# A change to a kernel

A Trainium2 kernel in raw Bass. Each change is traced through the code before it is run; then its result is given, and at the end why.

## The inputs

From the reference program:

~~~python
D_MODEL = 1024
BATCH = 1
SEQ = 1024
DEPTH = 1
DEC_BATCH = 8
DEC_SEQ = 1
PAST_LEN = 2048
PAGE_SIZE = 128
MIX_W = D_MODEL
ATTN_W = MIX_W // 2
POOL_W = MIX_W - ATTN_W
HEAD_DIM = 64
N_HEADS = ATTN_W // (2 * HEAD_DIM)
V_DIM = 2 * HEAD_DIM
IN_COLS = 3 * ATTN_W + POOL_W
POOL_WINDOWS = (2, 4, 8, 16)
N_POOL_GROUPS = len(POOL_WINDOWS)
POOL_GW = POOL_W // N_POOL_GROUPS
POOL_BUF = max(POOL_WINDOWS) - 1
ROPE_THETA = 10000.0
Q_BLOCK = 128
N_EXPERTS = 64
TOP_K = 8
N_EXPERT_GROUPS = 8
TOPK_GROUPS = 4
EXPERT_DIM = 256
SHARED_DIM = 256
ROUTED_SCALE = 2.5
MOE_BLOCK = 128
EPS = 1e-6
kernel_name = "hybrid_diffattn_pool_moe_step"
~~~

The reference program's inputs, by name, type and shape:

~~~text
x_prompt: float32 [1, 1024, 1024]
x_sample: float32 [8, 1, 1024]
c_prompt: float32 [1, 1024]
c_sample: float32 [8, 1024]
cache_k: float32 [1, 160, 128, 4, 128]
cache_v: float32 [1, 160, 128, 4, 128]
state_pool: float32 [1, 8, 15, 512]
page_table: int32 [8, 16]
ada_w: float32 [1, 1024, 6144]
ada_b: float32 [1, 6144]
pre_mix_g: float32 [1, 1024]
post_mix_g: float32 [1, 1024]
pre_ffn_g: float32 [1, 1024]
post_ffn_g: float32 [1, 1024]
w_in: float32 [1, 1024, 2048]
w_out: float32 [1, 1024, 1024]
lambda_q1: float32 [1, 64]
lambda_k1: float32 [1, 64]
lambda_q2: float32 [1, 64]
lambda_k2: float32 [1, 64]
subln_g: float32 [1, 128]
pool_w: float32 [1, 4, 128, 128]
pool_scale: float32 [1, 512]
router_w: float32 [1, 1024, 64]
router_bias: float32 [1, 64]
expert_w_gate: float32 [1, 64, 1024, 256]
expert_w_up: float32 [1, 64, 1024, 256]
expert_w_down: float32 [1, 64, 256, 1024]
shared_w_gate: float32 [1, 1024, 256]
shared_w_up: float32 [1, 1024, 256]
shared_w_down: float32 [1, 256, 1024]
~~~

## The kernel

This version passes the check below. Parts that the changes do not touch are left out, as marked.

~~~python
import math
from contextlib import ExitStack, contextmanager
import numpy as np
import concourse.bass as bass
from concourse import mybir
F32 = mybir.dt.float32
F32R = mybir.dt.float32r
I32 = mybir.dt.int32
U32 = mybir.dt.uint32
ALU = mybir.AluOpType
ACT = mybir.ActivationFunctionType
AX_X = mybir.AxisListType.X
RED = bass.bass_isa.ReduceOp
P = 128
# ... lines 15 to 31 left out
TOPK = 8
# ... lines 33 to 40 left out
PAIRS = NE // 2
MAIN = 3 * PAIRS
OVER = NTOK * TOPK // P
NBLK = MAIN + OVER
# ... lines 45 to 48 left out
NWIN = 3
MODS = 6
CAPS = [224] * 4 + [208] * 8 + [192] * 8 + [176] * 8 + [160] * 4 + [P] * PAIRS
def constants():
# ... lines 53 to 92 left out
    put("iota_p", np.tile(np.arange(NBLK), (P, 1)))
# ... lines 94 to 133 left out
def build(nc, ins, outs):
# ... lines 135 to 140 left out
    with ctx:
        ctx.enter_context(nc.allow_non_contiguous_dma(reason="small tables"))
        base = nc.sbuf_base + (-nc.sbuf_base) % 64
        def place(name, kb, shape, dt=F32):
            return nc.alloc_sbuf_tensor_at(name, shape, dt, offset=base + int(kb * 1024))
# ... lines 146 to 157 left out
        ps = ctx.enter_context(nc.psum_tensor("ps", [P, 8, 512], F32))
# ... lines 159 to 177 left out
        def c(name, rows=P):
# ... lines 179 to 265 left out
        with nc.Block() as block:
            @block.sync
            def _(sp):
# ... lines 269 to 285 left out
                def load_keys(first, end):
                    for p in range(first, min(end, NS * NPG)):
# ... lines 288 to 293 left out
                        keys, = addressed(sp, ck[bass.ds(page, 1)].rearrange("o p d -> p (o d)"))
# ... lines 295 to 374 left out
            def _(act):
# ... lines 376 to 384 left out
                def hT_copy(n, rows):
# ... lines 386 to 388 left out
                    act.activation((hT if n else hTs)[:, :, :], ps[:, 0:2, :].rearrange("p b (k t) -> p (b k) t", t=P)[:, :, 0:rows],
                                   ACT.Copy).then_inc(hT_here, 1)
                def z_v(n):
# ... lines 392 to 396 left out
                    act.activation(zb[n % 2][:, :], ps[:, 4, :], ACT.Copy).then_inc(z_here, 1)
                    act.wait_ge(v_proj, n)
                    act.activation(v_all[:, n - 1, :], ps[:, 5, :], ACT.Copy).then_inc(v_here, 1)
                def dT_copy(n, rows):
                    act.wait_ge(pool_mm, n + 1)
                    wait(act, y_mm, n)
                    act.activation(dT[:, :, 0:rows], ps[:, 6, :].rearrange("p (g t) -> p g t", t=P)[:, :, 0:rows],
                                   ACT.Copy).then_inc(dT_here, 1)
                def ada_copy(n, bank):
# ... lines 406 to 411 left out
                    act.activation(ae[:, n % 2, :], ps[0:AROWS, bank, 0:P], ACT.Copy).then_inc(ada_here, 1)
                def qkT_copy(n):
                    act.wait_ge(qk_tr, n)
                    wait(act, qT_out, 16 * (n - 1))
                    act.activation(qTs[:, :, :], ps[:, 0, :].rearrange("p (h t) -> p h t", t=P), ACT.Copy, scale=HD ** -0.5)
                    act.activation(kT[:, :, (n - 1) * P:n * P], ps[:, 1, :].rearrange("p (h t) -> p h t", t=P),
                                   ACT.Copy).then_inc(qkT_here, 1)
# ... lines 419 to 436 left out
                act.activation(cT[:, :, 0:NS + 1], ps[:, 0, 0:KC * (NS + 1)].rearrange("p (k n) -> p k n", k=KC),
                               ACT.Copy).then_inc(cT_here, 1)
# ... lines 439 to 443 left out
                for m in (A1, B1):
                    act.activation(mods[:, m, :], ps[:, 2 * m:2 * m + 2, :].rearrange("p b n -> p (b n)"), ACT.Copy
# ... lines 446 to 450 left out
                act.activation(samp[:, :, :], ps[0:32 * 3 + NS, 7, :].rearrange("p (a c) -> p a c", c=P), ACT.Copy
# ... lines 452 to 825 left out
        with nc.Block() as block:
            @block.sync
            def _(sp):
# ... lines 829 to 852 left out
                def load_values(p):
                    page = sp.value_load(tbl[0:1, p:p + 1], min_val=0, max_val=cache_v.shape[1] - 1)
                    vals, = addressed(sp, cv[bass.ds(page, 1)].rearrange("o p d -> p (o d)"))
# ... lines 856 to 950 left out
            def _(act):
# ... lines 952 to 960 left out
                def turned(s):
# ... lines 962 to 965 left out
                    act.activation(wtsT[s % 2][:, 0:i + 1, :], ps[:, 4:6, :].rearrange("p b (k t) -> p (b k) t", t=P)[:, 0:i + 1],
                                   ACT.Copy).then_inc(wt_here, 1)
# ... lines 968 to 973 left out
                def root_o(i):
                    act.wait_ge(o_sq, NH * i + NH)
                    act.activation(so[:, NH:2 * NH], so[:, 0:NH], ACT.Sqrt, bias=c("eps"), scale=1.0 / P).then_inc(o_root, 1)
                def root_m(i):
                    act.wait_ge(m_bias, i + 1)
                    act.activation(s3[:, 3:4], s3[:, 0:1], ACT.Sqrt, bias=s3[:, 2:3], scale=1.0 / D).then_inc(m_root, 1)
                def root_x(i):
                    act.wait_ge(x_bias, i + 1)
                    act.activation(s3[:, 7:8], s3[:, 4:5], ACT.Sqrt, bias=s3[:, 6:7], scale=1.0 / D).then_inc(x_root, 1)
                def round_pooled(i):
# ... lines 984 to 986 left out
                    act.activation(mix_hi[:, NH:, :], mixp[:, :, :], ACT.Copy).then_inc(hi_pool, 1)
                def round_attended(i):
                    act.wait_ge(oT_tr, i + 1)
                    act.activation(mix_hi[:, 0:NH, :], ps[:, 4, :].rearrange("p (h t) -> p h t", t=P), ACT.Copy,
                                   scale=subln[:, 0:1]).then_inc(hi_att, 1)
                def evict_m(i, half):
# ... lines 993 to 996 left out
                    act.activation(m_sb[:, cols], ps[:, 7, :], ACT.Copy).then_inc(m_here, 1)
# ... lines 998 to 1011 left out
                def evict_h2T(i, half, bank):
# ... lines 1013 to 1016 left out
                    act.activation(h2T[:, 4 * half:4 * half + 4, :], ps[:, bank, :].rearrange("p (k t) -> p k t", t=P), ACT.Copy
                                   ).then_inc(h2T_here, 1)
                def logits(i):
                    act.wait_ge(r_mm, i + 1)
                    act.activation(lg[:, i + 1, :], ps[:, 7, 0:NE], ACT.Copy).then_inc(lg_here, 1)
                def decoded(seq):
# ... lines 1023 to 1025 left out
                    act.activation(dec[:, :], ps[0:VROWS, 5 - 2 * (seq % 2), :], ACT.Copy).then_inc(dec_here, 1)
                    act.wait_ge(dec_here, seq + 1)
                    act.dma_start(dec_d[seq, 0:VROWS, :], dec[:, :]).then_inc(dec_out, 16)
                def evict_mS(half):
                    act.wait_ge(mS_mm, half + 1)
                    act.activation(mS[:, 512 * half:512 * half + 512], ps[0:NS, 7, :], ACT.Copy).then_inc(mS_here, 1)
                exponentials(0)
                for s in range(NI):
# ... lines 1034 to 1051 left out
                    if s < W_STEPS:
                        for c8 in (2 * s, 2 * s + 1):
                            act.wait_ge(w_here[c8 // 4], 16)
                            act.activation(w_hi[:, c8, :], w_raw[:, c8, :], ACT.Copy).then_inc(w_hi_made, 1)
                    for seq in closed_in(s):
                        decoded(seq)
                    if k == 0 and i >= 1:
# ... lines 1059 to 1063 left out
                        if i == 7:
                            act.wait_ge(samp_sq, 2)
                            act.activation(sS[0:NS, 3:4], sS[0:NS, 2:3], ACT.Sqrt, bias=c("eps", NS), scale=1.0 / D
                                           ).then_inc(samp_root, 1)
                    if s == 18:
                        act.wait_ge(samp_sq, 1)
                        act.activation(sS[:, 1:2], sS[:, 0:1], ACT.Sqrt, bias=c("eps", NS * NH), scale=1.0 / P).then_inc(samp_root, 1)
# ... lines 1071 to 1080 left out
                    if s == 20:
                        act.wait_ge(mpS_in, 16)
                        act.wait_ge(od_here, 1)
                        act.activation(msh[:, :, :], msr[:, :, :], ACT.Copy).then_inc(msh_made, 1)
# ... lines 1085 to 1089 left out
                act.activation(sS[0:NS, 5:6], sS[0:NS, 4:5], ACT.Sqrt, bias=c("eps", NS), scale=1.0 / D).then_inc(samp_root, 1)
# ... lines 1091 to 1106 left out
                act.activation(h2Ts[:, :, :], ps[:, 5, 0:KC * NS].rearrange("p (k t) -> p k t", t=NS), ACT.Copy).then_inc(h2S_here, 1)
# ... lines 1108 to 1110 left out
                act.activation(lg[0:NS, 0, :], ps[0:NS, 6, 0:NE], ACT.Copy).then_inc(lgS_here, 1)
# ... lines 1112 to 1475 left out
        T9 = NT + 1
# ... lines 1477 to 1487 left out
        top = place("top", 197.25, [P, T9, TOPK])
        dst_k = place("dst_k", 197.75, [P, T9, TOPK])
        wsum = place("wsum", 199.25, [P, 2, T9])
        dst_f = place("dst_f", 199.5, [P, T9 * TOPK])
        dst_i = place("dst_i", 199.8125, [P, T9 * TOPK], I32)
        rows_of = place("rows_of", 187, [P, 3, NE])
        ex = place("ex", 200.75, [NE, 16])
        key_r = place("key_r", 201, [NE, NE])
        cmp_e = place("cmp_e", 201.25, [NE, NE])
        cols_of = place("cols_of", 188, [NE, 3, NE])
        perm = place("perm", 189, [NE, NE])
        over_c = place("over_c", 189.25, [NE, NE])
        sums = place("sums", 154, [P, T9, NE])
        sums_made = sem("sums_made")
        tots = place("tots", 136, [P, T9, NE])
        blk_t = place("blk_t", 202, [P, T9 * TOPK], I32)
# ... lines 1504 to 1511 stand in the diff
        gu5_sb = [place(f"gu5_sb{j}", 190 + 2 * j, [P, 2 * F]) for j in range(2)]
        h5 = [place(f"h5_{j}", 203 + j, [P, F]) for j in range(2)]
        hT5 = [place(f"hT5_{j}", 139 + j, [P, FC, P]) for j in range(2)]
        zeros = place("zeros", 141, [P, D])
        tokb = place("tokb", 205, [P, NBLK], I32)
        raw_gu = [place(f"raw_gu{j}", 41 + 24 * ((j + 1) % RAWS), [P, 2, KC * F]) for j in range(RAWS)]
        raw_dn = [place(f"raw_dn{j}", 57 + 24 * ((j + 1) % RAWS), [P, FC, D]) for j in range(RAWS)]
        gu_in = [sem(f"gu_in{j}", keep=True) for j in range(RAWS)]
        dn_in = [sem(f"dn_in{j}", keep=True) for j in range(RAWS)]
        def rank_of(n):
            return n // 2 if n % 2 == 0 else NE - 1 - n // 2
        def load_gate_up(sp, n):
            e = sp.value_load(tbl[0:1, rank_of(n):rank_of(n) + 1], min_val=0, max_val=NE - 1)
            for h, w in enumerate((ew_gate, ew_up)):
                w_from, = addressed(sp, w[0][bass.ds(e, 1)].rearrange("o (p k) f -> p (o k f)", k=KC))
                sp.dma_start(raw_gu[n % RAWS][:, h, :], w_from).then_inc(gu_in[n % RAWS], 16)
            return e
        def load_down(sp, n, e):
            w_from, = addressed(sp, ew_down[0][bass.ds(e, 1)].rearrange("o (c p) n -> p (o c) n", p=P))
# ... lines 1531 to 1534 left out
        oh_p_made, oh_b_made, oh_b_ids, tok_mm = sem("oh_p_made"), sem("oh_b_made"), sem("oh_b_ids"), sem("tok_mm")
        wd_made, wsum_made, wd_scaled, wd_out = sem("wd_made"), sem("wsum_made"), sem("wd_scaled"), sem("wd_out")
        hx_in = [sem(f"hx_in{j}") for j in range(2)]
        y5_out = [sem(f"y5_out{j}") for j in range(2)]
        gu5, gu5_here, sg5_here, g5_made, h5_made, h5_tr, hT5_here, dn5, y5_here = (
            sem("gu5"), sem("gu5_here"), sem("sg5_here"), sem("g5_made"), sem("h5_made"), sem("h5_tr"), sem("hT5_here"), sem("dn5"), sem("y5_here"))
# ... lines 1541 to 1544 left out
        def route_sp(sp):
# ... lines 1546 to 1554 left out
            for t in range(T9):
                at_row, rows = rows_at(t)
                sp.dma_start(acc_d[1][at_row:at_row + rows, :], zeros[0:rows, :]).then_inc(zeros_out, 16)
                if t >= NWIN:
                    sp.dma_start(acc_d[0][at_row:at_row + rows, :], zeros[0:rows, :]).then_inc(zeros_out, 16)
            for t in range(2, NWIN):
# ... lines 1561 to 1569 left out
            sp.wait_ge(zeros_out, 16 * (2 * T9 - NWIN))
        def route_pool(pool):
# ... lines 1572 to 1590 left out
            for t in range(2, NWIN):
                products(t)
        def route_act(act):
            def gated(t):
# ... lines 1595 to 1598 left out
                act.activation(gu5_sb[t % 2][0:rows, :], ps[0:rows, 4 + t % 2, :], ACT.Copy).then_inc(gu5_here, 1)
                act.wait_ge(gu5_here, t + 1)
                act.activation(sg5[t % 2][0:rows, :], gu5_sb[t % 2][0:rows, 0:F], ACT.Sigmoid).then_inc(sg5_here, 1)
            def turned(t):
                _, rows = rows_at(t)
                act.wait_ge(h5_tr, t + 1)
                if t >= 2:
                    act.wait_ge(dn5, t - 1)
                act.activation(hT5[t % 2][:, :, 0:rows], ps[:, 4 + t % 2, 0:F].rearrange("p (c t) -> p c t", c=FC)[:, :, 0:rows],
                               ACT.Copy).then_inc(hT5_here, 1)
            def evict(t):
                at_row, rows = rows_at(t)
                act.wait_ge(dn5, t + 1)
                if t >= 2:
                    act.wait_ge(y5_out[t % 2], 16 * (t // 2))
                act.activation(y5[t % 2][0:rows, :], ps[0:rows, 6:8, :].rearrange("p b n -> p (b n)"), ACT.Copy
                               ).then_inc(y5_here, 1)
                act.wait_ge(y5_here, t + 1)
# ... lines 1617 to 1636 stand in the diff
                _, rows = rows_at(t)
                pe.wait_ge(hx_in[t % 2], 16 * (t // 2) + 16)
                if t >= 2:
                    pe.wait_ge(hT5_here, t - 1)
                for k in range(KC):
                    last = pe.matmul(ps[0:rows, 4 + t % 2, :].rearrange("p (a f) -> p a f", a=2), hx[t % 2][:, k, 0:rows],
                                     s_gu[:, :, k * F:(k + 1) * F], start=(k == 0), stop=(k == KC - 1))
                last.then_inc(gu5, 1)
            def turn_down(t):
                _, rows = rows_at(t)
                pe.wait_ge(h5_made, t + 1)
                for ch in range(FC):
                    last = pe.transpose(ps[:, 4 + t % 2, ch * P:ch * P + rows], h5[t % 2][0:rows, :].rearrange(
                        "t (p c) -> t c p", c=FC)[:, ch, :], c("ident", rows)[:, 0:rows])
                last.then_inc(h5_tr, 1)
                pe.wait_ge(hT5_here, t + 1)
                if t:
                    pe.wait_ge(y5_here, t)
                for half in range(2):
                    for ch in range(FC):
# ... lines 1657 to 1662 stand in the diff
            pe.wait_ge(mask_made, 1)
            first = ps[:, 0, :].rearrange("p (t e) -> p t e", e=NE)
            pe.matmul(first, c("before"), mask[:, 0:NT, :], start=True, stop=True)
            pe.matmul(ps[:, 1, 0:NE], c("before"), mask[:, NT, :], start=True, stop=False)
            pe.wait_ge(sums_made, 1)
            pe.matmul(first[:, 1:, :], c("ones"), sums[:, 0:NT - 1, :], start=False, stop=True, skip_group_check=True)
            pe.matmul(ps[:, 1, 0:NE], c("ones"), sums[:, NT - 1, :], start=False, stop=True)
            pe.matmul(ps[0:NE, 2, NE:NE + P], sums[:, NT, :], c("ones"), start=True, stop=True)
            pe.matmul(ps[:, 2, 0:NE], c("ones"), sums[:, NT, :], start=True, stop=True).then_inc(rank_mm, 1)
            pe.wait_ge(perm_made, 1)
            pe.matmul(ps[0:1, 3, 0:NE], c("block_id", NE), perm[:, :], start=True, stop=True).then_inc(order_mm, 1)
            pe.wait_ge(cols_made, 1)
            pe.matmul(ps[:, 2, 192:192 + 3 * NE], c("ones", NE), cols_of.rearrange("p a e -> p (a e)"), start=True, stop=True)
            pe.matmul(ps[0:NE, 2, 384:385], c("before", NE)[:, 0:NE], ex[:, 6:7], start=True, stop=True)
# ... lines 1677 to 1694 stand in the diff
                own(ins)
                own.wait()
            dve.wait_ge(rb_in, 16)
            dve.wait_ge(sig_here, 1)
            do(dve.tensor_tensor(sel[:, :, :], sig[:, :, :], rbias[:, :].unsqueeze(1).to_broadcast([P, T9, NE]), ALU.add))
            selg = sel.rearrange("p t (g e) -> p (t g) e", g=EG)
            at_pair = 0
            for d in range(1, EG):
                own(dve.tensor_tensor(pairs[:, :, at_pair:at_pair + EG - d], selg[:, :, 0:EG - d], selg[:, :, d:EG], ALU.add))
                at_pair += EG - d
            own.wait()
            do(dve.tensor_reduce(gsc[:, :], pairs[:, :, :], AX_X, ALU.max))
            gv = gsc[:, :].rearrange("p (t g) -> p t g", g=EG)
# ... lines 1708 to 1754 left out
            own(dve.tensor_scalar(light, rank, PAIRS - 0.5, None, ALU.is_gt))
            do(dve.tensor_scalar(first, rank, -6.0, float(2 * MAIN - 1), ALU.mult, ALU.add))
# ... lines 1757 to 1761 left out
            own(dve.tensor_scalar(shift, first, -float(P), float(MAIN * P), ALU.mult, ALU.add))
# ... lines 1763 to 1766 left out
            own(dve.tensor_scalar(cols_of[:, 2, :], c("before", NE)[:, 0:NE], over, float(P), ALU.mult, ALU.mult))
# ... lines 1768 to 1792 left out
            for t in range(T9):
                if t >= OH:
                    dve.wait_ge(tok_mm, t - OH + 1)
                dve.tensor_tensor(oh_b[t % OH][:, :, :], c("iota_p").unsqueeze(1).to_broadcast([P, TOPK, NBLK]),
                                  dst_b[:, t * TOPK:(t + 1) * TOPK].unsqueeze(2).to_broadcast([P, TOPK, NBLK]),
                                  ALU.is_equal).then_inc(oh_b_made, 1)
                dve.tensor_tensor(oh_p[t % OH][:, :, :], c("iota_p")[:, 0:P].unsqueeze(1).to_broadcast([P, TOPK, P]),
                                  dst_p[:, t * TOPK:(t + 1) * TOPK].unsqueeze(2).to_broadcast([P, TOPK, P]),
                                  ALU.is_equal).then_inc(oh_p_made, 1)
            dve.wait_ge(tok_mm, T9)
            dve.tensor_scalar(tokb[:, :], ps[:, 0, 0:NBLK], float(NTOK), None, ALU.add).then_inc(tok_ready, 1)
# ... lines 1804 to 1810 left out
        yb = [place(f"yb{j}", 17 + 4 * j, [P, D]) for j in range(2)]
        hi_gu = [place(f"hi_gu{j}", 137 + 24 * j, [P, 2, KC * F], F32R) for j in range(2)]
        hi_dn = [place(f"hi_dn{j}", 153 + 24 * j, [P, FC, D], F32R) for j in range(2)]
        lo_gu = [place(f"lo_gu{j}", 41 + 24 * ((j + 1) % RAWS), [P, 2, KC * F], F32R) for j in range(RAWS)]
        lo_dn = [place(f"lo_dn{j}", 57 + 24 * ((j + 1) % RAWS), [P, FC, D], F32R) for j in range(RAWS)]
        TOP = CAPS[0]
        xT_h = place("xT_h", 185, [P, KC * 2 * TOP], F32R)
        xT_l = [place("xT_lh", 33, [P, KC, P], F32R), place("xT_ll", 8.5, [P, KC, P], F32R)]
        hT_h = place("hT_h", 199, [P, FC, 2, TOP], F32R)
        hT_l = place("hT_l", 202.5, [P, FC, 2, P], F32R)
        half2 = place("half2", 2, [P, 2, TOP])
        gu_h = place("gu_h", 3.75, [P, 2, TOP])
        sg_h = place("sg_h", 5.5, [P, TOP])
        sg_l = place("sg_l", 6.375, [P, F])
# ... lines 1825 to 1831 stand in the diff
        sw2_in = sem("sw2_in")
        SH = range(NWIN, T9)
        hx2 = [place(f"hx2_{j}", 65 + 4 * j, [P, KC, P]) for j in range(T9 - NWIN)]
        hx2_in = [sem(f"hx2_in{j}") for j in range(T9 - NWIN)]
        wr_in = [sem(f"wr_in{j}") for j in range(4)]
        wslot_here = sem("wslot_here")
        xg_in = [sem(f"xg_in{j}") for j in range(2)]
        rows_out = [sem(f"rows_out{j}") for j in range(2)]
        x_tr, xT_hi_made, xT_made, gu_mm, sg_here, hb_made, h_tr, hT_hi_made, hT_made, dn_mm, y_here = (
            sem("x_tr"), sem("xT_hi_made"), sem("xT_made"), sem("gu_mm"), sem("sg_here"), sem("hb_made"), sem("h_tr"),
            sem("hT_hi_made"), sem("hT_made"), sem("dn_mm"), sem("y_here"))
        half2_here, sums_h, sgh_here, gated_h = sem("half2_here"), sem("sums_h"), sem("sgh_here"), sem("gated_h")
        hi_made, lo_made, xg_zero, dve4 = sem("hi_made"), sem("lo_made"), sem("xg_zero"), sem("dve4")
# ... lines 1845 to 1852 left out
        def turn_of(n, ch=1):
            return 3 * (n // 2) + (3 if n % 2 else 1 + ch)
        GU_CUTS, CUTS = 4, 6
        HEAVY_FIRST, HEAVY_MID, HEAVY_LATE, LIGHT_FIRST, LIGHT_LATE = range(5)
        def cuts_at(p, stage):
            heavy, light, after = 2 * p, 2 * p + 1, 2 * p + 2
            of = {HEAVY_FIRST: [(light, 0), (light, 1), (light, 2)],
                  HEAVY_MID: [(light, 3), (heavy, 4)],
                  HEAVY_LATE: [(heavy, 5), (light, 4)],
                  LIGHT_FIRST: [(light, 5), (after, 0), (after, 1)],
                  LIGHT_LATE: [(after, 2), (after, 3)]}[stage]
            return [(n, u) for n, u in of if n < NE]
# ... lines 1865 to 1867 left out
        for p in range(PAIRS):
            for stage in range(5):
                for cut in cuts_at(p, stage):
# ... lines 1871 to 1895 left out
        def experts_sp(sp):
            sp.wait_ge(dn5, NWIN)
# ... lines 1898 to 1908 left out
            for t in SH:
                sp.dma_start(hx2[t - NWIN][:, :, :], h2T_d[t].rearrange("p (k t) -> p k t", k=KC)).then_inc(hx2_in[t - NWIN], 16)
# ... lines 1911 to 1914 left out
        def experts_pool(pool):
            def gather(b):
                rows = rows_of_block(b)
                if b >= 2:
                    pool.wait_ge(x_tr, b - 1)
                pool.indirect_dma_start(out=xg[b % 2][0:rows, :], out_offset=None, in_=h2_d[:, :],
                                        in_offset=bass.IndirectOffsetOnAxis(ap=tokb[0:rows, b:b + 1], axis=0),
                                        bounds_check=NTOK - 1, oob_is_err=False).then_inc(xg_in[b % 2], 16)
                if b >= 4:
                    pool.wait_ge(wslot_here, b - 3)
                pool.indirect_dma_start(out=wr[b % 4][0:rows, :], out_offset=None, in_=wd_d[:, :],
                                        in_offset=bass.IndirectOffsetOnAxis(ap=tokb[0:rows, b:b + 1], axis=0),
                                        bounds_check=NTOK - 1, oob_is_err=False).then_inc(wr_in[b % 4], 16)
            def slot_weight(b):
# ... lines 1929 to 1937 stand in the diff
                pool.indirect_dma_start(out=acc_d[b % 2][:, :],
                                        out_offset=bass.IndirectOffsetOnAxis(ap=tokb[0:rows, b:b + 1], axis=0),
                                        in_=yb[b % 2][0:rows, :], in_offset=None, bounds_check=NTOK - 1, oob_is_err=False,
                                        compute_op=ALU.add).then_inc(rows_out[b % 2], 16)
            for j in range(2):
                pool.memset(xg[j][:, :], 0.0).then_inc(xg_zero, 1)
            for j in range(4):
                pool.memset(wr[j][:, :], 0.0).then_inc(xg_zero, 1)
# ... lines 1946 to 1964 stand in the diff
            def round_weights(cuts):
                for n, u in cuts:
                    if u < GU_CUTS:
                        act.wait_ge(gu_in[n % RAWS], 32 * (n // RAWS) + 32)
                        if n >= 2:
                            act.wait_ge(gu_mm, turn_of(n - 2))
                    else:
                        act.wait_ge(dn_in[n % RAWS], 16 * (n // RAWS) + 16)
                        if n >= 2:
                            act.wait_ge(dn_mm, last_block(n - 2) + 1)
                    act.activation(hi_cut(n, u), raw_cut(n, u), ACT.Copy).then_inc(hi_made, 1)
            def round_x(b):
                n = expert_of(b)
                act.wait_ge(x_tr, b + 1)
                if n >= 2:
                    act.wait_ge(gu_mm, turn_of(n - 2))
                act.activation(xT_part(b, 0), turned_x(b), ACT.Copy).then_inc(xT_hi_made, 1)
            def second_halves(p, ch):
                t, cap = 2 * p + ch, cap_of(2 * p)
                act.wait_ge(gu_mm, turn_of(2 * p, ch))
                if t:
                    act.wait_ge(sums_h, t)
                act.activation(half2[:, :, 0:cap], ps[:, 2:4, cap:2 * cap], ACT.Copy).then_inc(half2_here, 1)
            def gate_heavy(p, ch):
                t, cap = 2 * p + ch, cap_of(2 * p)
                act.wait_ge(sums_h, t + 1)
                if t:
                    act.wait_ge(gated_h, t)
                act.activation(sg_h[:, 0:cap], gu_h[:, gate_bank(p) - 2, 0:cap], ACT.Sigmoid).then_inc(sgh_here, 1)
            def round_h_heavy(p, ch):
                t, cap = 2 * p + ch, cap_of(2 * p)
                act.wait_ge(gated_h, t + 1)
                if p:
                    act.wait_ge(dn_mm, last_block(2 * p - 2) + 1)
                act.activation(hT_h[:, ch, 0, 0:cap], gu_h[:, gate_bank(p) - 2, 0:cap], ACT.Copy).then_inc(hT_hi_made, 1)
            def gate_light(p):
                act.wait_ge(gu_mm, turn_of(2 * p + 1))
                if p:
                    act.wait_ge(hb_made, p)
                act.activation(sg_l[:, :], ps[:, gate_bank(p), 0:F], ACT.Sigmoid).then_inc(sg_here, 1)
            def round_h_light(p):
                act.wait_ge(h_tr, p + 1)
                if p:
                    act.wait_ge(dn_mm, last_block(2 * p - 1) + 1)
                act.activation(hT_l[:, :, 0, :], ps[:, gate_bank(p), 0:F].rearrange("p (c t) -> p c t", c=FC), ACT.Copy
                               ).then_inc(hT_hi_made, 1)
            def evict(b):
                rows = rows_of_block(b)
                act.wait_ge(dn_mm, b + 1)
                act.wait_ge(wslot_here, b + 1)
# ... lines 2015 to 2027 stand in the diff
                if p:
                    evict(3 * p - 1)
                round_h_heavy(p, 0)
                round_weights(cuts_at(p, HEAVY_LATE))
                second_halves(p, 1)
                gate_heavy(p, 1)
                if p + 1 < PAIRS:
                    round_x(3 * p + 3)
                round_h_heavy(p, 1)
                round_weights(cuts_at(p, LIGHT_FIRST))
                gate_light(p)
                if p + 1 < PAIRS:
                    round_x(3 * p + 4)
                round_weights(cuts_at(p, LIGHT_LATE))
# ... lines 2042 to 2044 left out
            evict(MAIN - 1)
        def experts_pe(pe):
            def turn_x(b):
                pe.wait_ge(xg_in[b % 2], 16 * (b // 2) + 16)
                if b:
                    pe.wait_ge(xT_made, b)
                for k in range(KC):
                    last = pe.transpose(ps[:, k // 4, (k % 4) * P:(k % 4 + 1) * P],
                                        xg[b % 2].rearrange("t (p k) -> t k p", k=KC)[:, k, :], ident)
                last.then_inc(x_tr, 1)
            def gate_up_heavy(p, ch):
                n, cap = 2 * p, cap_of(2 * p)
                x = xT_heavy(n)
                pe.wait_ge(xT_made, 3 * p + 2)
# ... lines 2059 to 2064 stand in the diff
                        if h == 0 and ch == 0 and k % 2 == 0:
                            pe.wait_ge(lo_made, nth_cut[n, k // 2])
                        cols = slice(k * F + ch * P, k * F + (ch + 1) * P)
                        wh, wl = hi_gu[n % 2][:, h, cols], lo_gu[n % RAWS][:, h, cols]
                        if k < KC - 1:
                            pe.matmul(ps[:, bank, 0:2 * cap], wh, x[:, k, :, :].rearrange("p a t -> p (a t)"),
                                      start=(k == 0), stop=False)
                            pe.matmul(ps[:, bank, 0:cap], wl, x[:, k, 0, :], start=False, stop=False)
                        else:
                            pe.matmul(ps[:, bank, 0:cap], wl, x[:, k, 0, :], start=False, stop=False)
                            last = pe.matmul(ps[:, bank, 0:2 * cap], wh, x[:, k, :, :].rearrange("p a t -> p (a t)"),
                                             start=False, stop=True)
                last.then_inc(gu_mm, 1)
            def gate_up_light(p):
# ... lines 2079 to 2090 left out
            def down(b):
# ... lines 2092 to 2097 left out
                if b >= 2:
                    pe.wait_ge(y_here, b - 1)
                wh, wl = hi_dn[n % 2], lo_dn[n % RAWS]
                for half in range(2):
                    cols = slice(512 * half, 512 * half + 512)
                    for ch in range(FC):
                        for a, w in ((0, wh), (0, wl), (1, wh)):
                            last = pe.matmul(ps[0:rows, 4 + 2 * (b % 2) + half, :], hT[:, ch, a, tok], w[:, ch, cols],
                                             start=(ch == 0 and a == 0 and w is wh), stop=(ch == FC - 1 and a == 1))
                last.then_inc(dn_mm, 1)
            def turn_h(p):
                pe.wait_ge(hb_made, p + 1)
                for ch in range(FC):
                    last = pe.transpose(ps[:, gate_bank(p), ch * P:(ch + 1) * P], hb_l[:, ch * P:(ch + 1) * P], ident)
                last.then_inc(h_tr, 1)
# ... lines 2113 to 2119 stand in the diff
                gate_up_heavy(p, 1)
                if p + 1 < PAIRS:
                    turn_x(3 * p + 3)
                gate_up_light(p)
                if p + 1 < PAIRS:
                    turn_x(3 * p + 4)
                down(3 * p)
                down(3 * p + 1)
                turn_h(p)
            down(MAIN - 1)
        def experts_dve(dve):
            own = Own(dve, dve4)
            def rest_of_weights(cuts):
                for n, u in cuts:
                    dve.wait_ge(hi_made, nth_cut[n, u])
                    dve.tensor_tensor(lo_cut(n, u), raw_cut(n, u), hi_cut(n, u).bitcast(F32), ALU.subtract).then_inc(lo_made, 1)
            def rest_of_x(b):
                dve.wait_ge(xT_hi_made, b + 1)
                dve.tensor_tensor(xT_part(b, 1), turned_x(b), xT_part(b, 0).bitcast(F32), ALU.subtract).then_inc(xT_made, 1)
            def add_halves(p, ch):
                cap = cap_of(2 * p)
                dve.wait_ge(half2_here, 2 * p + ch + 1)
                if ch:
                    dve.wait_ge(hT_made, turn_of(2 * p, 0))
                elif p:
                    dve.wait_ge(hT_made, turn_of(2 * p - 2, 1))
                dve.tensor_tensor(gu_h[:, :, 0:cap], ps[:, 2:4, 0:cap], half2[:, :, 0:cap], ALU.add).then_inc(sums_h, 1)
            def gated(p, ch):
                t, cap = 2 * p + ch, cap_of(2 * p)
                gate, up = gu_h[:, gate_bank(p) - 2, 0:cap], gu_h[:, 3 - gate_bank(p), 0:cap]
                dve.wait_ge(sgh_here, t + 1)
                own(dve.tensor_tensor(gate, gate, sg_h[:, 0:cap], ALU.mult))
                own.wait()
                dve.tensor_tensor(gate, gate, up, ALU.mult).then_inc(gated_h, 1)
# ... lines 2154 to 2158 left out
            def gated_light(p):
                bank = ps[:, gate_bank(p), :]
                dve.wait_ge(sg_here, p + 1)
                own(dve.tensor_tensor(sg_l[:, :], sg_l[:, :], bank[:, 0:F], ALU.mult))
                own.wait()
                if p:
                    dve.wait_ge(h_tr, p)
                dve.tensor_tensor(hb_l[:, :], sg_l[:, :], bank[:, F:2 * F], ALU.mult).then_inc(hb_made, 1)
            def rest_of_h_light(p):
                dve.wait_ge(hT_hi_made, turn_of(2 * p + 1))
                dve.tensor_tensor(hT_l[:, :, 1, :], ps[:, gate_bank(p), 0:F].rearrange("p (c t) -> p c t", c=FC),
                                  hT_l[:, :, 0, :].bitcast(F32), ALU.subtract).then_inc(hT_made, 1)
            rest_of_x(0)
# ... lines 2172 to 2179 stand in the diff
                rest_of_h_heavy(p, 0)
                rest_of_weights(cuts_at(p, HEAVY_LATE))
                add_halves(p, 1)
                gated(p, 1)
                if p + 1 < PAIRS:
                    rest_of_x(3 * p + 3)
                rest_of_h_heavy(p, 1)
                rest_of_weights(cuts_at(p, LIGHT_FIRST))
                gated_light(p)
                if p + 1 < PAIRS:
                    rest_of_x(3 * p + 4)
                rest_of_weights(cuts_at(p, LIGHT_LATE))
                rest_of_h_light(p)
# ... lines 2193 to 2210 left out
        def blocks_over(eng):
            def used(o):
                return eng.value_load(used_over[0:1, bass.ds(o, 1)], min_val=0, max_val=1)
# ... lines 2214 to 2219 left out
        def overflow_sp(sp):
            sp.sem_inc(o_dn_mm, 1)
            sp.wait_ge(dn_mm, MAIN)
            with blocks_over(sp) as o:
                e = sp.value_load(tbl[0:1, bass.ds(o + NE, 1)], min_val=0, max_val=NE - 1)
                gate, up, down = addressed(sp, *(w[0][bass.ds(e, 1)].rearrange("o (p k) f -> p (o k f)", k=KC)
                                                 for w in (ew_gate, ew_up)),
                                           ew_down[0][bass.ds(e, 1)].rearrange("o (p c) n -> p (o c n)", c=FC))
# ... lines 2228 to 2231 left out
        def overflow_pool(pool):
            pool.sem_inc(o_x_tr, 1)
            pool.wait_ge(dn_mm, MAIN)
            with blocks_over(pool) as o:
                pool.wait_ge(o_x_tr, o + 1)
                pool.tensor_copy(o_idx[:, :], tokb[:, bass.ds(o + MAIN, 1)]).then_inc(o_pool, 1)
                pool.wait_ge(o_pool, o + 1)
                pool.sem_inc(o_idx_here, 1)
                pool.indirect_dma_start(out=xo[:, :], out_offset=None, in_=h2_d[:, :],
                                        in_offset=bass.IndirectOffsetOnAxis(ap=o_idx[:, 0:1], axis=0),
                                        bounds_check=NTOK - 1, oob_is_err=False).then_inc(o_x_in, 16)
                pool.indirect_dma_start(out=wro[:, :], out_offset=None, in_=wd_d[:, :],
                                        in_offset=bass.IndirectOffsetOnAxis(ap=o_idx[:, 0:1], axis=0),
                                        bounds_check=NTOK - 1, oob_is_err=False).then_inc(o_wr_in, 16)
                e = pool.value_load(tbl[0:1, bass.ds(o + NE, 1)], min_val=0, max_val=NE - 1)
                pool.wait_ge(o_wr_in, 16 * o + 16)
                pool.tensor_copy(wso[:, :], wro[:, bass.ds(e, 1)]).then_inc(o_ws_here, 1)
                pool.wait_ge(o_y_here, o + 2)
                pool.sem_inc(o_add, 1)
                pool.indirect_dma_start(out=acc_d[0][:, :], out_offset=bass.IndirectOffsetOnAxis(ap=o_idx[:, 0:1], axis=0),
# ... lines 2252 to 2255 left out
        def overflow_act(act):
            act.sem_inc(o_free, 1)
            with blocks_over(act) as o:
                act.wait_ge(o_gu_mm, o + 1)
                act.wait_ge(hb_made, PAIRS)
# ... lines 2261 to 2264 left out
                act.activation(yo[:, :], ps[:, 4:6, :].rearrange("p b n -> p (b n)"), ACT.Copy, scale=wso[:, 0:1]
# ... lines 2266 to 2269 left out
        def overflow_pe(pe):
            pe.sem_inc(o_y_here, 1)
            with blocks_over(pe) as o:
                pe.wait_ge(y_here, MAIN)
# ... lines 2274 to 2325 left out
        def finish_sp(sp):
# ... lines 2327 to 2345 left out
            for j in range(2):
                sp.wait_ge(rows_out[j], 16 * (MAIN // 2))
# ... lines 2348 to 2359 left out
        def finish_act(act):
            def gated(t):
                u = t - NWIN
# ... lines 2363 to 2366 left out
            def turned(t):
                u = t - NWIN
# ... lines 2369 to 2371 left out
                act.activation(hT6[u % 2].rearrange("p c t -> p (c t)"), ps[:, u % 2, 0:F], ACT.Copy).then_inc(hT6_here, 1)
            def norm(q):
# ... lines 2374 to 2382 left out
                act.activation(s6[q % 2][0:rows, 1:2], s6[q % 2][0:rows, 0:1], ACT.Sqrt, bias=c("eps", rows), scale=1.0 / D
# ... lines 2384 to 2391 left out
            gated(NWIN)
# ... lines 2393 to 2398 left out
        def finish_pe(pe):
            def gate_up(t):
                u = t - NWIN
# ... lines 2402 to 2408 left out
            def turn_down(t):
                u = t - NWIN
                pe.wait_ge(h6_made, u + 1)
                for ch in range(FC):
                    last = pe.transpose(ps[:, u % 2, ch * P:(ch + 1) * P],
                                        h6[u % 2].rearrange("t (p c) -> t c p", c=FC)[:, ch, :], ident)
                last.then_inc(h6_tr, 1)
                pe.wait_ge(hT6_here, u + 1)
                if u == 0:
                    pe.wait_ge(y_here, MAIN)
                if u >= 2:
                    pe.wait_ge(summed, SEQ_T.index(t - 2) + 1)
                for half in range(2):
                    for ch in range(FC):
                        last = pe.matmul(ps[:, 4 + 2 * (u % 2) + half, :], hT6[u % 2][:, ch, :],
                                         s_dn2[:, ch, 512 * half:512 * half + 512], start=(ch == 0), stop=(ch == FC - 1))
                last.then_inc(dn6, 1)
            pe.wait_ge(sw2_in, 48)
            gate_up(NWIN)
            for t in SH:
                if t + 1 < T9:
                    gate_up(t + 1)
                turn_down(t)
        def finish_dve(dve):
            own = Own(dve, dve6)
            def hidden(t):
                u = t - NWIN
# ... lines 2436 to 2442 left out
            def total(q):
# ... lines 2444 to 2448 left out
                if t in SH:
                    u = t - NWIN
# ... lines 2451 to 2472 left out
            hidden(NWIN)
# ... lines 2474 to 2532 left out
~~~

## The check

Each version is built for the chip and then run in the instruction-level simulator with its race detector on. The run must end, and the outputs must be finite and agree with the reference within bounds. A version can fail by a data race, a semaphore race, a deadlock, NaN or inf, wrong values, a read of memory that it has not written, or a refusal by the build. The simulator fills memory that was never written with NaN and refuses most reads of bytes that still belong to an earlier tile.

## Change 1, to the kernel above

~~~diff
--- before.py
+++ after.py
@@ -1504,8 +1504,8 @@
         dst_b = place("dst_b", 202.3125, [P, T9 * TOPK])
         dst_p = place("dst_p", 202.625, [P, T9 * TOPK])
         OH = 3
-        oh_p = [place(f"oh_p{j}", 160 + 4 * j, [P, TOPK, P]) for j in range(OH)]
-        oh_b = [place(f"oh_b{j}", 172 + 5 * j, [P, TOPK, NBLK]) for j in range(OH)]
+        oh_p = [place(f"oh_p{j}", 160 + 4 * j, [P, TOPK, P], F32R) for j in range(OH)]
+        oh_b = [place(f"oh_b{j}", 172 + 5 * j, [P, TOPK, NBLK], F32R) for j in range(OH)]
         y5 = [place(f"y5_{j}", dead + 4 * j, [P, D]) for j in range(2)]
         hx = [place(f"hx{j}", 145 + 4 * j, [P, KC, P]) for j in range(2)]
         sg5 = [place(f"sg5_{j}", 194 + j, [P, F]) for j in range(2)]
@@ -1617,20 +1617,27 @@
                 act.dma_start(acc_d[0][at_row:at_row + rows, :], y5[t % 2][0:rows, :]).then_inc(y5_out[t % 2], 16)
             def numbered(t):
                 act.wait_ge(oh_b_made, t + 1)
-                act.activation(oh_b[t % OH][:, :, :], oh_b[t % OH][:, :, :], ACT.Copy,
+                act.activation(oh_b[t % OH][:, :, :], oh_b[t % OH][:, :, :].bitcast(F32), ACT.Copy,
                                scale=c("ids")[:, t:t + 1]).then_inc(oh_b_ids, 1)
             act.activation(sig[:, :, :], lg[:, :, :], ACT.Sigmoid).then_inc(sig_here, 1)
             gated(0)
             gated(1)
             turned(0)
             evict(0)
+            numbered(0)
+            numbered(1)
             gated(2)
+            numbered(2)
             turned(1)
+            numbered(3)
+            numbered(4)
             evict(1)
-            for t in range(T9):
-                numbered(t)
+            numbered(5)
             turned(2)
+            numbered(6)
+            numbered(7)
             evict(2)
+            numbered(8)
             act.wait_ge(zeros_out, 16 * (2 * T9 - NWIN))
         def route_pe(pe):
             def gate_up(t):
@@ -1657,6 +1664,13 @@
                         last = pe.matmul(ps[0:rows, 6 + half, :], hT5[t % 2][:, ch, 0:rows],
                                          s_dn[:, ch, 512 * half:512 * half + 512], start=(ch == 0), stop=(ch == FC - 1))
                 last.then_inc(dn5, 1)
+            def slots_of(t):
+                pe.wait_ge(oh_p_made, t + 1)
+                pe.wait_ge(oh_b_ids, t + 1)
+                for k in range(TOPK):
+                    last = pe.matmul(ps[:, 0, 0:NBLK], oh_p[t % OH][:, k, :], oh_b[t % OH][:, k, 0:NBLK],
+                                     start=(t == 0 and k == 0), stop=(t == T9 - 1 and k == TOPK - 1))
+                last.then_inc(tok_mm, 1)
             pe.wait_ge(sw_in, 48)
             gate_up(0)
             gate_up(1)
@@ -1677,18 +1691,18 @@
             pe.matmul(ps[0:1, 2, 385:386], ex[:, 6:7], c("ones", NE)[:, 0:1], start=True, stop=True).then_inc(rows_mm, 1)
             turn_down(0)
             gate_up(2)
+            slots_of(0)
+            slots_of(1)
+            slots_of(2)
             turn_down(1)
-            for t in range(T9):
-                pe.wait_ge(oh_p_made, t + 1)
-                pe.wait_ge(oh_b_ids, t + 1)
-                for k in range(TOPK):
-                    last = pe.matmul(ps[:, 0, 0:NBLK], oh_p[t % OH][:, k, :], oh_b[t % OH][:, k, 0:NBLK],
-                                     start=(t == 0 and k == 0), stop=(t == T9 - 1 and k == TOPK - 1))
-                last.then_inc(tok_mm, 1)
+            slots_of(3)
+            slots_of(4)
+            turn_down(2)
+            for t in range(5, T9):
+                slots_of(t)
             pe.wait_ge(over_made, 1)
             pe.matmul(ps[0:1, 3, NE:NE + OVER], c("ones", NE)[:, 0:1], over_c[:, 0:OVER], start=True, stop=True
                       ).then_inc(over_mm, 1)
-            turn_down(2)
         def route_dve(dve):
             own = Own(dve, dve3)
             def do(ins):
@@ -1825,7 +1839,7 @@
         hb_l = place("hb_l", 7.375, [P, F])
         assert at["cos"][0] * 4 <= 2 * 1024 and 12.5 * 1024 <= at["iota_e"][0] * 4
         wr = [place(f"wr{j}", 206 + 0.25 * j, [P, NE]) for j in range(4)]
-        wslot = [place(f"wslot{j}", 207 + j / 32, [P, 1]) for j in range(4)]
+        wslot = [place(f"wslot{j}", 207 + j / 32, [P, 1]) for j in range(6)]
         s_gu2 = place("s_gu2", 89, [P, 2, KC * F])
         s_dn2 = place("s_dn2", 105, [P, FC, D])
         x1_5 = [place(f"x1_5{j}", 113 + 4 * j if j < 6 else 41 + 4 * (j - 6), [P, D]) for j in range(T9)]
@@ -1929,9 +1943,9 @@
                 r = rank_of(expert_of(b))
                 e = pool.value_load(tbl[0:1, r:r + 1], min_val=0, max_val=NE - 1)
                 pool.wait_ge(wr_in[b % 4], 16 * (b // 4) + 16)
-                if b >= 4:
-                    pool.wait_ge(y_here, b - 3)
-                pool.tensor_copy(wslot[b % 4][:, :], wr[b % 4][:, bass.ds(e, 1)]).then_inc(wslot_here, 1)
+                if b >= 6:
+                    pool.wait_ge(y_here, b - 5)
+                pool.tensor_copy(wslot[b % 6][:, :], wr[b % 4][:, bass.ds(e, 1)]).then_inc(wslot_here, 1)
             def scatter(b):
                 rows = rows_of_block(b)
                 pool.wait_ge(y_here, b + 1)
@@ -1946,19 +1960,30 @@
             pool.wait_ge(xg_zero, 6)
             pool.wait_ge(wd_out, 32)
             pool.wait_ge(tok_ready, 1)
-            gather(0)
-            gather(1)
+            for b in range(4):
+                gather(b)
             pool.wait_ge(zeros_out, 16 * (2 * T9 - NWIN))
             for j in range(2):
                 pool.wait_ge(y5_out[j], 16 * ((NWIN + 1 - j) // 2))
-            for b in range(MAIN):
-                if b + 2 < MAIN:
-                    gather(b + 2)
-                slot_weight(b)
-                if b >= 3:
-                    scatter(b - 3)
-            for b in range(MAIN - 3, MAIN):
-                scatter(b)
+            slot_weight(0)
+            slot_weight(1)
+            for p in range(PAIRS):
+                if p:
+                    scatter(3 * p - 2)
+                if p + 1 < PAIRS:
+                    gather(3 * p + 4)
+                slot_weight(3 * p + 2)
+                if p:
+                    scatter(3 * p - 1)
+                if p + 1 < PAIRS:
+                    gather(3 * p + 5)
+                    slot_weight(3 * p + 3)
+                    if p + 2 < PAIRS:
+                        gather(3 * p + 6)
+                    slot_weight(3 * p + 4)
+                scatter(3 * p)
+            scatter(MAIN - 2)
+            scatter(MAIN - 1)
             for j in range(2):
                 pool.wait_ge(rows_out[j], 16 * (MAIN // 2))
         def experts_act(act):
@@ -2015,13 +2040,13 @@
                 if b >= 2:
                     act.wait_ge(rows_out[b % 2], 16 * (b // 2))
                 act.activation(yb[b % 2][0:rows, :], ps[0:rows, 4 + 2 * (b % 2):6 + 2 * (b % 2), :].rearrange("p b n -> p (b n)"),
-                               ACT.Copy, scale=wslot[b % 4][0:rows, 0:1]).then_inc(y_here, 1)
+                               ACT.Copy, scale=wslot[b % 6][0:rows, 0:1]).then_inc(y_here, 1)
             round_x(0)
             round_weights([(0, u) for u in range(GU_CUTS)])
             round_x(1)
             for p in range(PAIRS):
+                round_weights(cuts_at(p, HEAVY_FIRST))
                 round_x(3 * p + 2)
-                round_weights(cuts_at(p, HEAVY_FIRST))
                 second_halves(p, 0)
                 gate_heavy(p, 0)
                 round_weights(cuts_at(p, HEAVY_MID))
@@ -2059,6 +2084,8 @@
                 if 2 * p + ch:
                     pe.wait_ge(sums_h, 2 * p + ch)
                 for h, bank in enumerate((gate_bank(p), 5 - gate_bank(p))):
+                    if h and ch == 0:
+                        turn_x(3 * p + 2)
                     if h and p and ch == 0:
                         pe.wait_ge(hT_made, turn_of(2 * p - 1))
                     for k in range(KC):
@@ -2113,7 +2140,6 @@
             turn_x(0)
             turn_x(1)
             for p in range(PAIRS):
-                turn_x(3 * p + 2)
                 gate_up_heavy(p, 0)
                 if p:
                     down(3 * p - 1)
@@ -2172,8 +2198,8 @@
             rest_of_weights([(0, u) for u in range(GU_CUTS)])
             rest_of_x(1)
             for p in range(PAIRS):
+                rest_of_weights(cuts_at(p, HEAVY_FIRST))
                 rest_of_x(3 * p + 2)
-                rest_of_weights(cuts_at(p, HEAVY_FIRST))
                 add_halves(p, 0)
                 gated(p, 0)
                 rest_of_weights(cuts_at(p, HEAVY_MID))
~~~

### Trace

1. Hunks in order.
   - `oh_p`, `oh_b` (160..172 and 172..187 KiB) become F32R at the same size.
   - `numbered` reads through `bitcast(F32)`. Its nine calls are spread among `gated/turned/evict`.
   - PE `slots_of(t)` (bank 0, `tok_mm`) is spread among the `turn_down` calls, and `turn_down(2)` moves before slots 5..8 and the over matmul.
   - `wslot` grows from 4 to 6 buffers, with its index and `y_here` wait.
   - Pool issues four gathers first, then a per-pair schedule.
   - ACT and DVE swap `HEAVY_FIRST` with x block 3p+2.
   - PE `turn_x(3p+2)` moves inside `gate_up_heavy(p, 0)`, between the two banks.

2. F32R legality and exactness. `oh_p` is written by a DVE `is_equal` into the F32R tile. `oh_b` is written by DVE, then rewritten by `act.activation(oh_b..., oh_b....bitcast(F32), ACT.Copy, scale=ids)`. Both matmul operands are F32R, with 128 stationary columns and 160 moving columns (NBLK = 96 + 64), output fp32. `oh_p` holds 0 or 1. `tokb` adds `NTOK` = 1032, so the ids appear to be token - 1032, magnitude at most 1032, which needs 11 significant bits. The Trainium skill does not give the F32R mantissa. Could it round the ids? The kernel's hi/lo weight split gets its accuracy from hi parts of roughly that width, and each output gets at most one non-zero product, so nothing accumulates rounding. Probably exact, not proved.

3. Route order, as a deadlock question. DVE builds t=0..2 freely; t>=3 waits `tok_mm >= t-2`. ACT: turned0 needs `h5_tr` 1 from `turn_down(0)`, evict0 needs `dn5` 1, then numbered 0 and 1. gated2 needs `gu5` 3, and PE issues `gate_up(2)` before `slots_of(0)`. After numbered2, PE runs slots 0..2 (`tok_mm` 3), then `turn_down(1)` whose `hT5_here` 2 comes from turned1 and `y5_here` 1 from evict0.

4. Continuing: numbered3 and 4 need `tok_mm` 1 and 2, both reached. evict1 needs `dn5` 2. numbered5 needs oh 5, `tok_mm` 3. PE slots 3 and 4 need `oh_b_ids` 5, reached. `turn_down(2)` needs turned2, which ACT reaches after numbered5, and `y5_here` 2 from evict1. numbered6 and 7 need `tok_mm` 4 and 5, given by slots 3 and 4. evict2 needs `dn5` 3. numbered8 needs oh 8, `tok_mm` 6, from `slots_of(5)`, whose ids came from numbered5. There is no cycle. Pool's `products(2)` is the last of its route, so the later `gated(2)` holds back no other pool work of the route.

5. PSUM during the open bank 0 group. `turn_down` writes banks 4/5 and 6/7 only, so no `start=True` clears bank 0 bits. Each matmul into bank 0 is one group from t=0,k=0 to t=8,k=7. DVE reads it after `tok_mm` 9, and `turn_x(0)` rewrites bank 0 only after `xg_in`, hence after `tok_ready`. The group stays intact.

6. `dn5` changed meaning: `sp.wait_ge(dn5, NWIN)` formerly implied that all route PE work was done; now slots 5..8 and the over matmul can be pending. What can SP overwrite? The raw slots start at 41 KiB; the oh tiles (160..187) and `over_c` (189.25) do not lie at the printed raw bases 41/57 plus multiples of 24 unless `RAWS` exceeds 4, and `hi_gu` starts at 137. `tots` (136) is consumed in ranking, before oh 0, which precedes `dn5` 3. Lines 1898-1908 are left out; the printed addresses show no overlap.

7. ACT overwriting oh tiles: `hi_gu[1]` at 161..177, `hi_dn[0]` at 153..161 and `xT_h` at 185..199 overlap oh and `over_c`. `round_x(0)` comes first and waits `x_tr` 1; that follows `xg_in`, `tok_ready`, `tok_mm` 9. The over matmul precedes `turn_x(0)` on PE, and the Trainium skill's TensorE page says matmuls complete in program order. `hi_gu[0]` (137..153) covers `hT5`, zeros and `hx`; evict2's `dn5` 3 and ACT's `zeros_out` wait come before it. Ordered.

8. Pool start. gather(2) waits `x_tr >= 1`, gather(3) `x_tr >= 2`. `turn_x(1)` needs only gather(1) and `xT_made` 1, i.e. `round_x(0)`/`rest_of_x(0)`, the first acts of both engines. `wr[2]` and `wr[3]` were memset under `xg_zero` 6. gathers 2 and 3 write `xg` and `wr` only, so the later `zeros_out` and `y5_out` waits still precede every scatter.

9. Coverage. Gathers: 0..3, then 4,5,6 at p=0, 7,8,9 at p=1, ..., 91,92,93 at p=29, 94,95 at p=30. Slot weights: 0,1, then 2,3,4, ..., 95 at p=31. Scatters: 0; 1,2,3; ...; 91,92,93; 94; 95. All are monotone, so the `wslot_here`, `xg_in` and `rows_out` counts keep their meaning. `rows_out` ends at 48 scatters per parity, `16 * (MAIN // 2)`.

10. Pool deadlock at a middle pair p. scatter(3p-2) needs evict(3p-2), down at the end of p-1; its x, slot and scatter(3p-4) are already issued. gather(3p+4) needs `x_tr` 3p+3, the transpose inside `gate_up_heavy(p, 0)`, whose block was gathered at p-1. scatter(3p-1) needs evict(3p-1), after `HEAVY_MID`, which waits for scatter(3p-3), already issued. gather(3p+5) needs `turn_x(3p+3)`, whose gather was the last of p-1. gather(3p+6) needs `turn_x(3p+4)`, gathered in this trip. scatter(3p) needs evict(3p), which waits for scatter(3p-2). evict(3p+1) waits for scatter(3p-1). Everything needed comes earlier on Pool. Lines 2042-2044 presumably hold the last evicts.

11. `wslot` reuse: slot 6 overwrites `wslot[0]` after `y_here >= 1`, i.e. evict(0); slot b waits b-5, evict(b-6). Exact. `wr[b % 4]` reuse waits `wslot_here >= b-3`, the copy of b-4. Space: the new buffers sit at 207.125 and 207.15625 KiB, 4 bytes each, below 208. Another tile there is not visible in the printed lines, so this stays a small doubt.

12. Moved `turn_x(3p+2)`. Its waits are `xg_in` and `xT_made >= 3p+2`, which the heavy gate-up already waited for. At h=1 the first bank has had `stop=True`; the transposes write banks 0/1, gates use 2/3. For h=0 PE needs `lo_made` for heavy cuts 0..3, made before `HEAVY_FIRST` (at p=0 by the explicit loop, later by `LIGHT_FIRST`/`LIGHT_LATE`). ACT in `HEAVY_FIRST` waits `gu_mm` turn_of(2p-1) = 3p, already past; then `round_x(3p+2)` waits `x_tr` 3p+3, which PE gives before any wait on that result. `gate_up_light` comes later. Nothing circular.

13. ACT and DVE swapped alike: `nth_cut` counts only cuts, `xT_hi_made` counts only x, so both numberings hold. `second_halves(p,0)` still follows on `gu_mm` 3p+1.

14. Weighing. No certain fault appears. The riskiest access is ACT and SP reusing route memory now that `dn5` 3 arrives early; `pool.wait_ge(tok_ready, 1)` ahead of the gathers, then `x_tr`, closes the ACT part. Remaining doubts are the hidden SP loads, the two new `wslot` addresses and F32R on ids. The forecast is a pass.

Verdict before the run: it passes the check (chance of passing: 82 in 100).

### Result

The version failed with a data race.

~~~text
RaceCondition: Single-core race (core 0)
WRITE(xT_ll_9911) without proper synchronization with prior op READ(y5_1_9872) that updates y5_out1 to 16, but this WRITE only waited on y5_out1 >= 0 since its last clear or decrement (48 increments before that are not counted). The prior op is SDMA packets on HWDGE queue of Activation (qActDynamicHW) engines 0,1,2,3,4,5,6,7,8,9,10,11,12,13,14,15 (#52 on engine 0).
Prior Instruction I-14159 : ACT DMACopy wait:S[y5_here]>=2 out=[dt.float32@acc0_d_set:[[1024, 128], [1, 1024]]] in=[dt.float32@y5_1_9872_set:[[1024, 128], [1, 1024]]] queue=qActDynamicHW mode=Copy oob_is_err=True cce_op=AluOpType.bypass single_packet=False ant_dge_precooked=True  update:S[y5_out1]+=16
Current Instruction I-23230 : DVE TensorTensor wait:S[xT_hi_made]>=3 out=[dt.float32r@xT_ll_9911_set:[[1024, 128], [1, 1024]]] in=[dt.float32@ps_set:[[4096, 128], [1, 1024]], dt.float32@xT_lh_9910_set:[[1024, 128], [1, 1024]]] op=AluOpType.subtract  update:S[xT_made]++1
~~~

## Trying a fix

The message names the output DMA of `evict(1)`, which reads `y5_1` and raises `y5_out1` to 16, and the DVE write of `xT_ll` in `rest_of_x(2)` (`xT_hi_made` >= 3). `xT_ll` at 8.5 KiB shares bytes with `y5_1`. Formerly Pool waited on `y5_out` before `gather(2)`; `xg_in`, `turn_x(2)`, `x_tr` and `round_x(2)` carried that order to DVE. `for b in range(4)` puts `gather(2)` ahead of the wait, so the chain no longer contains it. A repair must complete the output DMAs before block 2 is gathered. Moving gathers 2 and 3 below Pool's waits does so, and also covers `half2` and the later small tiles, whose first write follows `turn_x(2)`; a wait in DVE alone would guard one write only.

~~~diff
--- before.py
+++ after.py
@@ -1961,9 +1961,11 @@
             pool.wait_ge(wd_out, 32)
             pool.wait_ge(tok_ready, 1)
-            for b in range(4):
-                gather(b)
+            gather(0)
+            gather(1)
             pool.wait_ge(zeros_out, 16 * (2 * T9 - NWIN))
             for j in range(2):
                 pool.wait_ge(y5_out[j], 16 * ((NWIN + 1 - j) // 2))
+            gather(2)
+            gather(3)
             slot_weight(0)
             slot_weight(1)
~~~

Pool now sees `y5_out0` at 32 and `y5_out1` at 16 before `gather(2)`, so `xg_in[0]` at 32 carries both to PE, ACT and DVE. Gather order and counts stay the same. The output DMAs need none of the expert blocks, and gathers 2 and 3 need only `x_tr` 1 and 2 from blocks 0 and 1, so no cycle forms. What remains is the earlier `dn5` signal to SP and the two added `wslot` addresses; a pass is likely. Chance of passing: 86 in 100.

The patched version passed the check.

The run confirms that Pool's `y5_out` waits, set again ahead of `gather(2)`, close the race; the patched version was not run on a chip. The order is real. It gives up the early gathers 2 and 3, which now also wait for `zeros_out`. "A repair must complete the output DMAs before block 2 is gathered" is false: before the reused bytes are written is enough. "would guard one write only" is false too: in `rest_of_x(2)` a wait also precedes the `gu_h` writes on DVE, but not `half2`. Waits on ACT before `half2` and on DVE before `xT_ll` are another place.

## Why change 1 failed

The deciding rule is the Trainium skill's DMA page: only the full completion increment shows that a DMA is done. Before the change, Pool waited for both full `y5_out` counts ahead of `gather(2)`, and the other engines got that order through block 2.

The chip also lacks the order. A late DMA would send wrong data to `acc_d[0]`, but a long chain separates the two, and no run here shows actual harm.

The trace in hindsight. Step 8 stopped short. It saw gathers 2 and 3 move ahead of the `y5_out` waits and closed with "gathers 2 and 3 write `xg` and `wr` only, so the later `zeros_out` and `y5_out` waits still precede every scatter". That sentence is true, but the step assumed that those waits guarded only scatters. Through `xg_in` they also guarded the DVE and ACT writes that follow block 2, and the patched version passes with that path restored.

Step 7 listed reused route memory but left out `y5` and the low region from `half2` to `xT_ll`. Its "Ordered" holds for the tiles that it names, but neither `dn5` nor `zeros_out` counts the reads of `y5`. Step 14 was false where it said that `tok_ready` and then `x_tr` close the ACT part: in the changed order neither covers those reads, so the write of `half2` on ACT is not covered either.

The printed code gave enough to ask, though the value of `dead` is left out: `y5` stands at `dead + 4 * j`, the new tiles lie between 2 and 12.5 KiB, and the assert on `at["cos"]` and `at["iota_e"]` marks that range as reused constants. Asking which wait in the printed lines of `experts_dve` covers `y5_out` finds none. The deadlock and coverage counts of steps 3, 4, 9 and 10 hold on recount.

To carry over. When a DMA or gather is moved ahead of a semaphore wait, follow its completion to the other engines and check which of their writes into reused memory had relied on that wait, beyond the instructions still behind it on the same queue.
